# A change to a kernel

A Trainium2 kernel in Tile. Each change is traced through the code before it is run; then its result is given, and at the end why.

## The inputs

From the reference program:

~~~python
D_MODEL = 1024
BATCH = 1
SEQ = 256
DEPTH = 2
N_MIXERS = 2
PLE_DIM = 256
FFN_HIDDEN = ((8 * D_MODEL // 3 + 255) // 256) * 256
DA_HEADS = 8
DA_HEAD_DIM = D_MODEL // (2 * DA_HEADS)
Q_BLOCK = 128
NA_HEADS = 16
NA_HEAD_DIM = D_MODEL // NA_HEADS
GRID_W = 64
NA_KR = 8
NA_KC = 16
NORM_EPS = 1e-6
SUBLN_EPS = 1e-5
DEPTH_2 = 1
N_META = 16
D_MIX = D_MODEL
HEAD_DIM = 64
D_ATTN = D_MIX // 2
N_ATTN_HEADS = D_ATTN // HEAD_DIM
D_CONV = D_MIX - D_ATTN
N_CONV_GROUPS = D_CONV // HEAD_DIM
CONV_WIDTH = 3
D_FF = 4 * D_MODEL
EPS = 1e-5
NEG_INF = -1e30
D_IN_PROJ = 3 * D_ATTN + N_ATTN_HEADS + 3 * D_CONV
_drawn_inputs = setup_inputs
def setup_inputs(seed=0):
    out = dict(first_inputs(seed))
    for name, value in second_inputs(seed + 1).items():
        if name != "x":
            out[name + "_2"] = value
    return out
def setup_inputs(seed=0):
    import zlib
    import numpy as np
    out = dict(_drawn_inputs(seed))
    spreads = {}
    factors = {'norm_ple': 4.416,
     'da_lambda_k1': 8.0,
     'da_lambda_q2': 8.0,
     'out_norm_g_2': 3.834,
     'norm_mlp_g_2': 3.586,
     'final_norm_g_2': 2.697}
    for name, (base, spread) in spreads.items():
        noise = np.random.default_rng([zlib.crc32(name.encode()), seed]).standard_normal(out[name].shape)
        drawn = base * np.exp(spread * noise) if base else spread * noise
        out[name] = __import__('jax').numpy.asarray(drawn.astype(out[name].dtype))
    for name, factor in factors.items():
        out[name] = (out[name] * factor).astype(out[name].dtype)
    return out
~~~

## The kernel

This version passes the check below. Parts that the changes do not touch are left out, as marked.

~~~python
from contextlib import ExitStack
import concourse.bass as bass
import concourse.tile as tile
from concourse import mybir
from concourse._compat import with_exitstack
F32 = mybir.dt.float32
F32R = mybir.dt.float32r
AF = mybir.ActivationFunctionType
ALU = mybir.AluOpType
AX = mybir.AxisListType
PSUM = bass.MemoryType.PSUM
D = 1024
T = 256
NK = 8
FH = 2816
NFB = FH // 128
NMETA = 16
L2 = T + NMETA
NHALF = 313
RAWB = 8
HB = 5
LA = HB - 2
# ... lines 23 to 34 left out
C_ID, C_DIST, C_MASK, C_IND, NCST = 0, 128, 640, 1184, 1186
class WeightStream:
    def __init__(self, nc, W, rawp, hp):
        self.nc, self.W, self.rawp, self.hp = nc, W, rawp, hp
        self.plan = []
# ... lines 40 to 46 stand in the diff
            t = self.rawp.tile([128, 1024], F32, tag="raw", name=f"raw{j}")
            for c in range(0, 1024, 256 if j == 0 else 1024):
                e = c + (256 if j == 0 else 1024)
                self.nc.sync.dma_start(out=t[:, c:e], in_=self.W[j][:, c:e])
            self.raw[j] = t
            self.ndma += 1
# ... lines 53 to 59 stand in the diff
            for c in range(0, 1024, 256 if j == 0 else 1024):
                e = c + (256 if j == 0 else 1024)
                nc.vector.tensor_tensor(out=lo[:, c:e], in0=raw[:, c:e],
                                        in1=hi[:, c:e].bitcast(F32), op=ALU.subtract)
# ... lines 64 to 66 left out
    def hi_to(self, n):
        for j in range(self.nhi, min(n, NHALF)):
            self.load_to(j + 1)
            hi = self.hp.tile([128, 1024], F32R, tag="whi", name=f"whi{j}", bufs=HB + 1)
            for c in range(0, 1024, 256 if j == 0 else 1024):
                e = c + (256 if j == 0 else 1024)
                self.nc.scalar.copy(out=hi[:, c:e], in_=self.raw[j][:, c:e])
            self.parts[j] = hi
            self.nhi += 1
    def defer(self, fn, keep=3):
# ... lines 77 to 82 stand in the diff
    def take(self, src, n=1):
        i = len(self.plan)
        j, s = divmod(i, 8)
        assert s + n <= 8
        for q in range(n):
            name, layer, r, c = src
            self.plan.append((name, layer, r, c + 128 * q))
        if s == 0:
            self.conv_to(j + 1 + self.la)
            self.flush()
            for _ in range(min(self.pace, len(self.slow))):
                self.slow.pop(0)()
        for old in [q for q in self.parts if q < j]:
            del self.parts[old]
        hi, lo = self.parts[j]
        return hi[:, 128 * s:128 * (s + n)], lo[:, 128 * s:128 * (s + n)]
@with_exitstack
def tile_two_block_transformer(
    ctx: ExitStack,
    tc: tile.TileContext,
    W: bass.AP,
    xT: bass.AP,
    pT: bass.AP,
    metaT: bass.AP,
    vecs: bass.AP,
# ... lines 108 to 114 stand in the diff
    rawp = ctx.enter_context(tc.tile_pool(name="rawp", bufs=RAWB))
    hp = ctx.enter_context(tc.tile_pool(name="hp", bufs=HB))
    cp = ctx.enter_context(tc.tile_pool(name="cp", bufs=1))
    xp = ctx.enter_context(tc.tile_pool(name="xp", bufs=2))
    tp = ctx.enter_context(tc.tile_pool(name="tp", bufs=3))
    psp = ctx.enter_context(tc.tile_pool(name="psp", bufs=8, space=PSUM))
    ws = WeightStream(nc, W, rawp, hp)
    def mm_bank(name="mm"):
        return psp.tile([128, 512], F32, tag="ps", name=name)
    def aux_bank(name="aux"):
        return psp.tile([128, 512], F32, tag="ps", name=name)
    def tmp(tag, n=T, dt=F32, bufs=None):
        return tp.tile([128, n], dt, tag=tag, name=tag, **({"bufs": bufs} if bufs else {}))
# ... lines 128 to 142 left out
    meta = cp.tile([128, NK, NMETA], F32, name="meta")
    nc.sync.dma_start(out=meta, in_=metaT)
    ws.load_to(RAWB)
    ident = cs[:, C_ID:C_ID + 128]
    ones = cp.tile([128, 128], F32, name="ones")
    dve.memset(ones, 1.0)
    onesn = cp.tile([128, 2], F32, name="onesn")
# ... lines 150 to 152 left out
    def V(name, k=0):
        o, n = VEC[name]
        return vec[:, o + k:o + k + 1]
    def mm3(ps, w, x, start, stop):
        wh, wl = w
        xh, xl = x
# ... lines 159 to 165 stand in the diff
            banks = {m: mm_bank(f"mm{m}") for m in g}
            for k in range(nk):
# ... lines 168 to 174 stand in the diff
                    yield step
    def run(steps, hooks=None):
        for i, s in enumerate(steps):
            s()
            if hooks and i in hooks:
                hooks[i]()
    class Norm:
        def __init__(self, g, eps, last=False):
# ... lines 183 to 186 left out
        def block(self, k):
            if not self.last:
                self.x[k] = split_scaled(h[k], V(self.g, k), f"x{k}", later=True)
            self.sumsq(k)
        def sumsq(self, k):
            if k == 0:
                act.activation(out=self.acc, in_=h[k], func=AF.Square)
            else:
                sq = tmp("sq", bufs=2)
# ... lines 196 to 198 left out
        def col(self):
            ws.flush()
            self.r = col_rstd(self.acc, self.eps)
            self.dg = diag(self.r)
        def bcast(self):
            ps = bcast_mm(self.dg)
            self.rb = cp.tile([128, T], F32, tag="rb", name="rb", bufs=2)
            act.copy(out=self.rb, in_=ps[:, :T])
            return ps
        def rhs(self, k):
            return self.x[k]
    def split_scaled(src, gcol, tag, n=T, later=False):
        xh = xp.tile([128, L2], F32R, tag=f"h{tag}", name=f"h{tag}")
        xl = xp.tile([128, L2], F32R, tag=f"l{tag}", name=f"l{tag}")
        split_into(xh[:, :n], xl[:, :n], src, gcol, later)
        return xh[:, :n], xl[:, :n]
    def split_into(xh, xl, src, gcol, later=False):
# ... lines 216 to 224 left out
        ps = aux_bank("colps")
        for tb in range(2):
# ... lines 227 to 229 left out
    def rpow(m, n=2, tag="rc"):
        r = cp.tile([128, 8], F32, tag=tag, name=tag, bufs=4)
        pool.tensor_tensor(out=r[:, :n], in0=m[:, :n], in1=mhalf[:, :n], op=ALU.pow)
        return r
    def col_rstd(acc, eps):
        ms = col_ms(acc)
        m = cp.tile([128, 8], F32, tag="mc", name="mc", bufs=4)
        dve.tensor_scalar(out=m[:, :2], in0=ms, scalar1=eps, scalar2=None, op0=ALU.add)
        return rpow(m)
    def diag(r):
        dg = tmp("dg", bufs=2)
        for tb in range(2):
# ... lines 242 to 244 left out
    def bcast_mm(dg):
        ps = aux_bank("bps")
        for tb in range(2):
            s = slice(128 * tb, 128 * tb + 128)
            pe.matmul(out=ps[:, s], lhsT=ones, rhs=dg[:, s], start=True, stop=True)
        return ps
    def transpose(out, in_):
# ... lines 252 to 267 stand in the diff
            st = {}
            order = [(w, b) for b in range(NFB) for w in ("ffn_w_gate", "ffn_w_up")]
            def evict(m, ps):
                w, b = order[m]
                if w == "ffn_w_gate":
                    g1 = tmp("t1")
# ... lines 274 to 277 left out
                else:
                    hd = tmp("t3")
                    dve.tensor_tensor(out=hd, in0=ps[:, :T], in1=st.pop(b), op=ALU.mult)
                    hh = fp.tile([128, T], F32R, name=f"hh{b}")
                    hl = fp.tile([128, T], F32R, name=f"hl{b}")
                    act.copy(out=hh, in_=hd)
                    ws.defer(lambda: dve.tensor_tensor(
# ... lines 285 to 296 stand in the diff
        def evict(m, ps):
            g1 = tmp("t1")
            dve.tensor_tensor(out=g1, in0=ps[:, :T], in1=nm.rb, op=ALU.mult)
            s = tmp("t2")
            act.activation(out=s, in_=g1, func=AF.Sigmoid)
            t = tmp("t3")
            dve.tensor_tensor(out=t, in0=s, in1=proj[m], op=ALU.mult)
            dve.tensor_tensor(out=h[m], in0=h[m], in1=t, op=ALU.add)
            nxt.block(m)
# ... lines 306 to 321 stand in the diff
            nxt.block(m)
        if not late:
            return gemm_steps(NK, range(NK), lambda c: (name, layer, 128 * c),
                              lambda k: parts[k], evict)
        def steps():
            banks = {}
# ... lines 328 to 340 left out
    def take_n(it, n):
        for _ in range(n):
            s = next(it, None)
            if s is None:
                return
            s()
    def v_natural(name, nm, evict, ahead=None):
        banks = [[mm_bank(f"v{tb}{n}") for n in range(2)] for tb in range(2)]
        for k in range(NK):
            if ahead:
                ahead(k)
            xh, xl = nm.rhs(k)
            for n in range(2):
                wh, wl = ws.take((name, 0, 128 * k, 2 * D + 512 * n), 4)
                for tb in range(2):
                    s = slice(128 * tb, 128 * tb + 128)
                    ps = banks[tb][n]
                    pe.matmul(out=ps, lhsT=xh[:, s], rhs=wh, start=(k == 0), stop=False)
                    pe.matmul(out=ps, lhsT=xh[:, s], rhs=wl, start=False, stop=False)
                    pe.matmul(out=ps, lhsT=xl[:, s], rhs=wh, start=False, stop=(k == NK - 1))
            if k == (NK - 1 if ahead else 2):
# ... lines 362 to 369 stand in the diff
    def diff_attention(nm, nxt):
        with ExitStack() as es:
# ... lines 372 to 380 left out
            def evict_v(tb, n, ps):
                act.activation(out=vt[tb][:, 512 * n:512 * n + 512], in_=ps, func=AF.Copy,
                               scale=nm.r[:, tb:tb + 1])
            def ahead(k):
                if k == 0:
                    nm.block(0)
# ... lines 387 to 393 stand in the diff
            dve.tensor_tensor(out=lp, in0=vec[:, o0:o0 + 2], in1=vec[:, o0 + 2:o0 + 4], op=ALU.mult)
            lps = aux_bank("lps")
            pe.matmul(out=lps[:, :2], lhsT=ones, rhs=lp, start=True, stop=True)
            le = ap.tile([128, 2], F32, name="le", bufs=1)
            act.activation(out=le, in_=lps[:, :2], func=AF.Exp)
            lam = ap.tile([128, 1], F32, name="lam", bufs=1)
# ... lines 400 to 406 stand in the diff
                kt = ap.tile([128, T], F32, tag="k", name="k")
                def evict(m, ps):
# ... lines 409 to 415 stand in the diff
                bt = ap.tile([128, 2, T], F32, tag="bt", name="bt", bufs=2)
                act.mul(out=bt, in_=dist, mul=2.0 ** -(i + 1))
# ... lines 418 to 420 left out
                ps = [aux_bank(f"sc{m}") for m in range(2)]
# ... lines 422 to 462 left out
            def av(i):
                s = S[i]
                ps = aux_bank("av")
                for qb in range(2):
                    for kb in range(2):
                        pe.matmul(out=ps[:, 128 * qb:128 * qb + 128],
# ... lines 469 to 474 stand in the diff
                    sl = slice(128 * qb, 128 * qb + 128)
                    act.activation(out=sq[:, sl], in_=ps[:, sl], func=AF.Square,
                                   accum_out=ss[:, qb:qb + 1])
                m = ap.tile([128, 2], F32, tag="ms", name="ms")
                dve.tensor_scalar(out=m, in0=ss, scalar1=1.0 / 128, scalar2=1e-5, op0=ALU.mult,
# ... lines 480 to 493 stand in the diff
                    transpose(ps[:, sl], s["on"][:, sl])
                o[i] = split_scaled(ps[:, :T], sub8, f"x{i}")
            wo = out_proj("da_w_o", 0, o, nxt, late=True)
            H = 8
            for i in range(H):
                project(i)
# ... lines 500 to 502 left out
                    scores(i - 1)
                if i >= 2:
# ... lines 505 to 510 stand in the diff
            trans(H - 2)
# ... lines 512 to 525 stand in the diff
        with ExitStack() as es:
            ap = es.enter_context(tc.tile_pool(name="na", bufs=3))
            vt = [ap.tile([128, D], F32, name=f"v{tb}", bufs=1) for tb in range(2)]
            bv = ap.tile([128, D], F32, name="bv", bufs=1)
# ... lines 530 to 541 left out
            def evict_v(tb, n, ps):
                sl = slice(512 * n, 512 * n + 512)
# ... lines 544 to 546 left out
            S = {}
            def project(j):
                qt = ap.tile([128, T], F32, tag="q", name="q")
                kt = ap.tile([128, T], F32, tag="k", name="k")
                def evict(m, ps):
# ... lines 552 to 615 left out
            def av(j):
                s = S.pop(j)
                ps = aux_bank("av")
                for hh in range(2):
                    for kb in range(2):
                        c0 = 128 * j + 64 * hh
                        pe.matmul(out=ps[64 * hh:64 * hh + 64, :T], lhsT=vt[kb][:, c0:c0 + 64],
                                  rhs=s["aT"][hh][:, kb], start=(kb == 0), stop=(kb == 1))
# ... lines 624 to 631 stand in the diff
            for i in range(H):
                project(i)
# ... lines 634 to 646 left out
            take_n(wo, 12)
            trans(H - 1)
            take_n(wo, 4)
            av(H - 1)
            run(wo)
    class Norm2(Norm):
# ... lines 653 to 685 stand in the diff
            self.sumsq(k)
            sq = self.acc2 if k == 0 else tmp("sq2", bufs=2)
            act.activation(out=sq, in_=h[k], func=AF.Square, scale=V("nfin", k))
            if k:
                ws.defer(lambda: dve.tensor_tensor(
                    out=self.acc2, in0=self.acc2, in1=sq, op=ALU.add))
        def col(self):
            ws.flush()
            self.r = col_rstd(self.acc, self.eps)
            ms2 = col_ms(self.acc2)
            m = cp.tile([128, 8], F32, tag="mc", name="mc2", bufs=4)
            dve.tensor_tensor(out=m[:, :2], in0=ms2, in1=self.r[:, :2], op=ALU.mult)
            dve.tensor_tensor(out=m[:, :2], in0=m[:, :2], in1=self.r[:, :2], op=ALU.mult)
            dve.tensor_scalar(out=m[:, :2], in0=m[:, :2], scalar1=1e-5, scalar2=None, op0=ALU.add)
            r2 = rpow(m)
            dve.tensor_tensor(out=r2[:, :2], in0=r2[:, :2], in1=self.r[:, :2], op=ALU.mult)
            self.dg = diag(r2)
            self.dg1 = diag(self.r)
        def bcast(self):
            ps = bcast_mm(self.dg)
            act.copy(out=self.R[:, NMETA:], in_=ps[:, :T])
            ps = bcast_mm(self.dg1)
            self.rb = cp.tile([128, T], F32, tag="rb", name="rb1", bufs=2)
            act.copy(out=self.rb, in_=ps[:, :T])
    def mixer2(nm, nxt):
        with ExitStack() as es:
# ... lines 712 to 715 left out
            R8 = ap.tile([128, T], F32, name="R8", bufs=1)
            R2 = ap.tile([128, L2], F32, name="R2", bufs=1)
            cum = ap.tile([32, L2], F32, name="cum", bufs=1)
            cumq = ap.tile([128, 2, 8], F32, name="cumq", bufs=1)
            S = {j: {} for j in range(4)}
            o = {}
            QK = {"k": 512, "q": 0, "v": 1024, "f": 1536, "b": 1544, "c": 2056, "u": 2568}
            def after_bcast():
                nm.bcast()
                act.mul(out=R8, in_=nm.R[:, NMETA:], mul=-0.125)
                act.activation(out=R2, in_=nm.R, func=AF.Square)
            def gate(ps):
                def t(nm_):
# ... lines 729 to 754 stand in the diff
                    c0 = NMETA + 128 * qb
                    pe.transpose(out=ps[:, 32 * qb:32 * qb + 32], in_=cum[:, c0:c0 + 128],
                                 identity=ident[:32, :32])
                dve.tensor_copy(out=cumq, in_=ps[:, :64].rearrange("p (a b) -> p a b", a=2)[:, :, :8])
            def evict_qkv(what, j, ps):
                s = S[j]
                if what == "f":
                    gate(ps)
                elif what == "k":
                    s["k"] = ap.tile([128, L2], F32, tag="k", name="k")
# ... lines 765 to 771 stand in the diff
            def rhs_all(k):
                xh, xl = nm.x[k]
                return xh, xl
# ... lines 775 to 784 stand in the diff
                for i, (a, b) in enumerate(((16, 144), (144, 272), (0, 16))):
                    pe.transpose(out=ps[:b - a, 128 * i:128 * i + 128], in_=s["vT"][:, a:b],
                                 identity=ident)
                v = ap.tile([128, 3, 128], F32, tag="v", name="v")
                act.copy(out=v[:, :2], in_=ps[:, :256].rearrange("p (a b) -> p a b", a=2))
                act.copy(out=v[:16, 2], in_=ps[:16, 256:384])
                s["v"] = v
            def scores(j):
# ... lines 793 to 796 left out
                for hh in range(2):
# ... lines 798 to 803 left out
                    for qb in range(2):
                        nk = NMETA + 128 * (qb + 1)
# ... lines 806 to 809 left out
                    for qb in range(2):
                        nk = NMETA + 128 * (qb + 1)
# ... lines 812 to 842 left out
            def av(j):
# ... lines 844 to 861 left out
                on = ap.tile([128, 4, 64], F32, tag="on", name="on")
                dve.tensor_tensor(out=on, in0=ps[:, :T].rearrange("p (a b) -> p a b", a=4),
                                  in1=rs.to_broadcast([128, 4, 64]), op=ALU.mult)
                sq = tmp("sq", bufs=2)
                act.activation(out=sq, in_=on.rearrange("p a b -> p (a b)"), func=AF.Square)
                ss = ap.tile([128, 4], F32, tag="ss", name="ss")
                dve.tensor_reduce(out=ss, in_=sq.rearrange("p (a b) -> p a b", a=4), axis=AX.X,
                                  op=ALU.add)
                dve.tensor_scalar(out=ss, in0=ss, scalar1=1.0 / 64, scalar2=1e-5, op0=ALU.mult,
# ... lines 871 to 880 stand in the diff
                    transpose(ps[:, sl], on[:, sl])
                o[j] = split_scaled(ps[:, :T], V("ong", j), f"x{j}")
            C = {}
            def evict_conv(what, j, ps):
                if what == "c":
                    C["cu"] = ap.tile([128, L2], F32, tag="cu", name="cu")
                    dve.tensor_tensor(out=C["cu"], in0=ps[:, :L2], in1=R2, op=ALU.mult)
                elif what == "u":
# ... lines 889 to 891 left out
                    act.activation(out=y, in_=cu[:, 14:14 + T], func=AF.Copy, scale=V("cw", j))
                    for kk in (1, 2):
                        dve.scalar_tensor_tensor(out=y, in0=cu[:, 14 + kk:14 + kk + T],
                                                 scalar=V("cw", 4 * kk + j), in1=y, op0=ALU.mult,
                                                 op1=ALU.add)
                    C["y"] = y
# ... lines 898 to 904 stand in the diff
                    C[j] = (y, sq)
# ... lines 906 to 912 stand in the diff
                for tb in range(2):
                    pe.matmul(out=ps[:, 2 * tb:2 * tb + 2], lhsT=sq[:, 128 * tb:128 * tb + 128],
                              rhs=ind, start=True, stop=True)
                m = ap.tile([128, 4], F32, tag="cm", name="cm")
                dve.tensor_scalar(out=m, in0=ps[:, :4], scalar1=1e-5, scalar2=None, op0=ALU.add)
                r = ap.tile([128, 4, 1], F32, tag="cr", name="cr")
                pool.tensor_tensor(out=r[:, :, 0], in0=m, in1=mhalf[:, :4], op=ALU.pow)
                re = ap.tile([128, 4, 64], F32, tag="cre", name="cre")
                dve.tensor_copy(out=re, in_=r.to_broadcast([128, 4, 64]))
                C["re", j] = re
            def conv_out(j):
                y, _ = C.pop(j)
                re = C.pop(("re", j)).rearrange("p a b -> p (a b)")
                ps = aux_bank("cT")
                for tb in range(2):
                    sl = slice(128 * tb, 128 * tb + 128)
# ... lines 929 to 968 stand in the diff
            hid = {}
            def bc():
                ps = nm.bcast()
                act.activation(out=r2b, in_=ps[:, :T], func=AF.Square)
            for half in range(2):
                def evict(m, ps):
                    rl = tmp("t2")
                    act.activation(out=rl, in_=ps[:, :T], func=AF.Relu)
                    sq = tmp("t1")
                    dve.tensor_tensor(out=sq, in0=rl, in1=rl, op=ALU.mult)
                    hh = fp.tile([128, T], F32R, tag=f"hh{m}", name=f"hh{m}")
                    hl = fp.tile([128, T], F32R, tag=f"hl{m}", name=f"hl{m}")
                    act.copy(out=hh, in_=sq)
                    ws.defer(lambda: dve.tensor_tensor(
# ... lines 983 to 998 stand in the diff
                for m in g:
                    def step(k=k, m=m, banks=banks):
                        mm3(banks[m][:, :T], ws.take(("w_ff2_2", 0, 2048 * half + 128 * k, 128 * m)),
                            hid[k], k == 0, k == nk - 1)
# ... lines 1003 to 1008 stand in the diff
    diff_attention(n, nf)
    npl = Norm("nple0", 1e-6)
    ffn(0, nf, npl)
    n = Norm("nmix1", 1e-6)
    ple(0, npl, n)
# ... lines 1014 to 1034 stand in the diff
    c = np.zeros((128, NCST), np.float32)
    c[:, C_ID:C_ID + 128] = np.eye(128, dtype=np.float32)
    p = np.arange(128)[:, None]
    kk = np.arange(T)[None, :]
    for qb in range(2):
        c[:, C_DIST + T * qb:C_DIST + T * qb + T] = np.abs(128 * qb + p - kk)
# ... lines 1041 to 1046 left out
def _layout(inp, np):
    f = {k: np.asarray(v) for k, v in inp.items()}
    def cols(a):
# ... lines 1050 to 1082 left out
    meta = f["meta_tokens_2"].T.reshape(NK, 128, NMETA).transpose(1, 0, 2)
# ... lines 1084 to 1088 left out
    for i, (name, layer, r, c) in enumerate(plan):
# ... lines 1090 to 1098 left out
def kernel(**inputs):
    import numpy as np
    import concourse.bacc as bacc
    from concourse.bass_utils import run_bass_kernel_spmd
    lay = {k: np.ascontiguousarray(v) for k, v in _layout(inputs, np).items()}
# ... lines 1104 to 1114 stand in the diff
~~~

## The check

Each version is built for the chip and then run in the instruction-level simulator with its race detector on. The run must end, and the outputs must be finite and agree with the reference within bounds. A version can fail by a data race, a semaphore race, a deadlock, NaN or inf, wrong values, a read of memory that it has not written, or a refusal by the build. The simulator fills memory that was never written with NaN and refuses most reads of bytes that still belong to an earlier tile. Tile gives a tile its slot at its first write; tiles of one tag take their slots in the order in which the code first writes them, while other ready work may be reordered; a deadlock over slots is found when the kernel is built.

## Change 1, to the kernel above

~~~diff
--- before.py
+++ after.py
@@ -40,7 +40,7 @@
         self.raw, self.parts = {}, {}
         self.ndma = self.nconv = self.nhi = 0
         self.later, self.slow = [], []
-        self.la, self.pace = 0, 3
+        self.la, self.pace = 1, 3
     def load_to(self, n):
         while self.ndma < min(n, NHALF):
             j = self.ndma
@@ -53,7 +53,7 @@
     def conv_to(self, n):
         nc = self.nc
         for j in range(self.nconv, min(n, NHALF)):
-            self.hi_to(j + (2 if self.la else 1))
+            self.hi_to(j + (2 if self.la > 1 else 1))
             raw = self.raw.pop(j)
             hi = self.parts[j]
             lo = self.hp.tile([128, 1024], F32R, tag="wlo", name=f"wlo{j}")
@@ -77,6 +77,9 @@
         while len(self.later) > keep:
             self.later.pop(0)()
         self.later.append(fn)
+    def run_slow(self):
+        while self.slow:
+            self.slow.pop(0)()
     def flush(self):
         while self.later:
             self.later.pop(0)()
@@ -108,7 +111,7 @@
     bvb: bass.AP,
     nab: bass.AP,
     cst: bass.AP,
-    outT: bass.AP,
+    out: bass.AP,
 ):
     nc = tc.nc
     pe, act, dve, pool = nc.tensor, nc.scalar, nc.vector, nc.gpsimd
@@ -159,7 +162,7 @@
         pe.matmul(out=ps, lhsT=wh, rhs=xh, start=start, stop=False)
         pe.matmul(out=ps, lhsT=wl, rhs=xh, start=False, stop=False)
         pe.matmul(out=ps, lhsT=wh, rhs=xl, start=False, stop=stop)
-    def gemm_steps(nk, cols, src, rhs, evict, first=4, n=T):
+    def gemm_steps(nk, cols, src, rhs, evict, first=2, n=lambda m: T):
         nm = len(cols)
         groups = [list(range(min(first, nm)))] + [[m] for m in range(first, nm)]
         for g in groups:
@@ -168,7 +171,10 @@
                 for m in g:
                     def step(k=k, m=m, banks=banks):
                         name, layer, c = src(cols[m])
-                        mm3(banks[m][:, :n], ws.take((name, layer, 128 * k, c)), rhs(k),
+                        x = rhs(k)
+                        if n(m) == T:
+                            x = tuple(a[:, -T:] for a in x)
+                        mm3(banks[m][:, :n(m)], ws.take((name, layer, 128 * k, c)), x,
                             k == 0, k == nk - 1)
                         if k == nk - 1:
                             evict(m, banks[m])
@@ -252,16 +258,20 @@
         k = in_.shape[0]
         pe.transpose(out=out, in_=in_, identity=ident[:k, :k])
     proj = [cp.tile([128, T], F32, name=f"proj{k}") for k in range(NK)]
-    def ple_proj(i):
+    pparts = {}
+    def ple_prep(i):
         ph = tp.tile([128, 2, T], F32R, tag="ph", name="ph", bufs=1)
         pl = tp.tile([128, 2, T], F32R, tag="pl", name="pl", bufs=1)
         act.copy(out=ph, in_=pin[:, i])
         dve.tensor_tensor(out=pl, in0=pin[:, i], in1=ph.bitcast(F32), op=ALU.subtract)
+        pparts[i] = ph, pl
+    def ple_proj(i):
+        ph, pl = pparts[i]
         def evict(m, ps):
             act.copy(out=proj[m], in_=ps[:, :T])
         return gemm_steps(2, range(8), lambda c: ("ple_w_proj", i, 128 * c),
                           lambda k: (ph[:, k], pl[:, k]), evict, first=1)
-    def ffn(i, nm, nxt):
+    def ffn(i, nm, nxt, mid=()):
         with ExitStack() as es:
             fp = es.enter_context(tc.tile_pool(name=f"ffn{i}", bufs=1))
             hid = {}
@@ -285,12 +295,14 @@
                         out=hl, in0=hd, in1=hh.bitcast(F32), op=ALU.subtract))
                     hid[b] = (hh, hl)
             run(gemm_steps(NK, order, lambda c: (c[0], i, 128 * c[1]), nm.rhs, evict),
-                {9: nm.col, 19: nm.bcast})
+                {9: nm.col, 13: nm.bcast})
             def evict2(m, ps):
                 t = tmp("t1")
                 dve.tensor_tensor(out=t, in0=ps[:, :T], in1=nm.rb, op=ALU.mult)
                 dve.tensor_tensor(out=h[m], in0=h[m], in1=t, op=ALU.add)
                 nxt.block(m)
+                if m < len(mid):
+                    mid[m]()
             run(gemm_steps(NFB, range(NK), lambda c: ("ffn_w_down", i, 128 * c),
                            lambda k: hid[k], evict2))
     def ple(i, nm, nxt):
@@ -306,16 +318,16 @@
         gate = gemm_steps(NK, range(NK), lambda c: ("ple_w_gate", i, 128 * c), nm.rhs, evict)
         pj = ple_proj(i) if i else iter(())
         take_n(pj, 4)
-        take_n(gate, 10)
+        take_n(gate, 9)
         nm.col()
         take_n(pj, 2)
-        take_n(gate, 10)
+        take_n(gate, 4)
         nm.bcast()
-        take_n(pj, 2)
-        take_n(gate, 12)
-        for _ in range(4):
+        take_n(gate, 3)
+        for _ in range(5):
             take_n(pj, 2)
             take_n(gate, 8)
+        run(gate)
     def out_proj(name, layer, parts, nxt, late=False):
         def evict(m, ps):
             dve.tensor_tensor(out=h[m], in0=ps[:, :T], in1=h[m], op=ALU.add)
@@ -362,8 +374,6 @@
                 nm.col()
             if k == 4 and not ahead:
                 nm.bcast()
-        if ahead:
-            nm.bcast()
         for tb in range(2):
             for n in range(2):
                 evict(tb, n, banks[tb][n])
@@ -387,7 +397,7 @@
                 ws.flush()
                 if k + 1 < NK:
                     nm.block(k + 1)
-                ws.la = min(LA, k)
+                ws.la = min(LA, max(1, k))
             v_natural("da_w_qkv", nm, evict_v, ahead)
             o0 = VEC["lam"][0]
             lp = ap.tile([128, 2], F32, name="lp", bufs=1)
@@ -400,7 +410,9 @@
             dve.tensor_scalar(out=lam, in0=le[:, 0:1], scalar1=le[:, 1:2], scalar2=lam_init,
                               op0=ALU.subtract, op1=ALU.add)
             rb8 = ap.tile([128, T], F32, name="rb8", bufs=1)
-            act.mul(out=rb8, in_=nm.rb, mul=-0.125)
+            def bc():
+                nm.bcast()
+                act.mul(out=rb8, in_=nm.rb, mul=-0.125)
             S = {}
             def project(i):
                 qt = ap.tile([128, T], F32, tag="q", name="q")
@@ -409,7 +421,7 @@
                     dve.tensor_tensor(out=(qt, kt)[m], in0=ps[:, :T], in1=(rb8, nm.rb)[m],
                                       op=ALU.mult)
                 run(gemm_steps(NK, range(2), lambda c: ("da_w_qkv", 0, D * c + 128 * i), nm.rhs,
-                               evict, first=1))
+                               evict, first=1), None if i else {4: bc})
                 S[i] = dict(q=qt, k=kt)
             def scores(i):
                 s = S[i]
@@ -469,6 +481,10 @@
                                   lhsT=s["aT"][:, kb, 128 * qb:128 * qb + 128],
                                   rhs=vt[kb][:, 128 * i:128 * i + 128],
                                   start=(kb == 0), stop=(kb == 1))
+                s["av"] = ps
+            def av_norm(i):
+                s = S[i]
+                ps = s["av"]
                 ss = ap.tile([128, 2], F32, tag="ss", name="ss")
                 sq = tmp("sq", bufs=2)
                 for qb in range(2):
@@ -480,14 +496,17 @@
                                   op1=ALU.add)
                 r = rpow(m)
                 on = ap.tile([128, T], F32, tag="on", name="on", bufs=2)
-                for qb in range(2):
-                    sl = slice(128 * qb, 128 * qb + 128)
-                    dve.tensor_scalar(out=on[:, sl], in0=ps[:, sl], scalar1=r[:, qb:qb + 1],
-                                      scalar2=None, op0=ALU.mult)
+                def scale():
+                    for qb in range(2):
+                        sl = slice(128 * qb, 128 * qb + 128)
+                        dve.tensor_scalar(out=on[:, sl], in0=ps[:, sl], scalar1=r[:, qb:qb + 1],
+                                          scalar2=None, op0=ALU.mult)
+                ws.defer(scale)
                 s["on"] = on
             o = {}
             def outT_(i):
                 s = S.pop(i)
+                ws.flush()
                 ps = aux_bank("oT")
                 for qb in range(2):
                     sl = slice(128 * qb, 128 * qb + 128)
@@ -505,6 +524,8 @@
                     av(i - 2)
                 if i >= 1:
                     combine(i - 1)
+                if i >= 2:
+                    av_norm(i - 2)
                 if i >= 3:
                     outT_(i - 3)
             take_n(wo, 16)
@@ -512,14 +533,15 @@
             scores(H - 1)
             av(H - 2)
             combine(H - 1)
+            av_norm(H - 2)
             outT_(H - 3)
-            take_n(wo, 4)
+            take_n(wo, 6)
             outT_(H - 2)
-            take_n(wo, 4)
             trans(H - 1)
-            take_n(wo, 4)
+            take_n(wo, 2)
             av(H - 1)
-            take_n(wo, 7)
+            av_norm(H - 1)
+            take_n(wo, 11)
             outT_(H - 1)
             run(wo)
     def nbr_attention(nm, nxt):
@@ -624,8 +646,8 @@
                 xh = xp.tile([128, L2], F32R, tag=f"hx{j}", name=f"hx{j}")
                 xl = xp.tile([128, L2], F32R, tag=f"lx{j}", name=f"lx{j}")
                 act.copy(out=xh[:, :T], in_=ps[:, :T])
-                dve.tensor_tensor(out=xl[:, :T], in0=ps[:, :T], in1=xh[:, :T].bitcast(F32),
-                                  op=ALU.subtract)
+                ws.defer(lambda: dve.tensor_tensor(
+                    out=xl[:, :T], in0=ps[:, :T], in1=xh[:, :T].bitcast(F32), op=ALU.subtract))
                 o[j] = (xh[:, :T], xl[:, :T])
             wo = out_proj("na_w_o", 0, o, nxt, late=True)
             H = 8
@@ -653,33 +675,37 @@
         def __init__(self):
             super().__init__("nfin", 1e-6)
             self.acc2 = tmp("acc2", bufs=1)
+        def prep0(self):
             self.gg = cp.tile([128, NK], F32, name="gg")
             o1, o2 = VEC["nfin"][0], VEC["nmix2"][0]
             dve.tensor_tensor(out=self.gg, in0=vec[:, o1:o1 + NK], in1=vec[:, o2:o2 + NK],
                               op=ALU.mult)
+            self.accm = tmp("accm", 128, bufs=1)
+            dve.memset(self.accm, 0.0)
+            mq = tmp("mq", 128, bufs=1)
+            act.activation(out=mq, in_=meta.rearrange("p k t -> p (k t)"), func=AF.Square)
+            dve.tensor_reduce(out=self.accm[:, :NMETA],
+                              in_=mq.rearrange("p (k t) -> p t k", k=NK), axis=AX.X, op=ALU.add)
+        def prep1(self):
+            ps = aux_bank("colm")
+            pe.matmul(out=ps[:, :2], lhsT=self.accm, rhs=onesn, start=True, stop=True)
+            m = cp.tile([128, 8], F32, tag="mc", name="mcm", bufs=4)
+            dve.tensor_scalar(out=m[:, :1], in0=ps[:, 0:1], scalar1=1e-5, scalar2=None, op0=ALU.add)
+            r = rpow(m, 1)
+            self.dgm = tmp("dgm", 128, bufs=1)
+            ws.defer(lambda: dve.tensor_scalar(out=self.dgm, in0=ident, scalar1=r[:, 0:1],
+                                               scalar2=None, op0=ALU.mult))
+        def prep2(self):
+            ps = aux_bank("bm")
+            pe.matmul(out=ps[:, :128], lhsT=ones, rhs=self.dgm, start=True, stop=True)
+            self.R = cp.tile([128, L2], F32, name="R")
+            act.copy(out=self.R[:, :NMETA], in_=ps[:, :NMETA])
+        def prep3(self):
             for k in range(NK):
                 xh = xp.tile([128, L2], F32R, tag=f"hx{k}", name=f"hx{k}")
                 xl = xp.tile([128, L2], F32R, tag=f"lx{k}", name=f"lx{k}")
                 split_into(xh[:, :NMETA], xl[:, :NMETA], meta[:, k], V("nmix2", k))
                 self.x[k] = (xh, xl)
-            accm = tmp("accm", 128, bufs=1)
-            dve.memset(accm, 0.0)
-            mq = tmp("mq", 128, bufs=1)
-            act.activation(out=mq, in_=meta.rearrange("p k t -> p (k t)"), func=AF.Square)
-            dve.tensor_reduce(out=accm[:, :NMETA], in_=mq.rearrange("p (k t) -> p t k", k=NK),
-                              axis=AX.X, op=ALU.add)
-            ps = aux_bank("colm")
-            pe.matmul(out=ps[:, :2], lhsT=accm, rhs=onesn, start=True, stop=True)
-            m = cp.tile([128, 8], F32, tag="mc", name="mcm", bufs=4)
-            dve.tensor_scalar(out=m[:, :1], in0=ps[:, 0:1], scalar1=1e-5, scalar2=None, op0=ALU.add)
-            r = rpow(m, 1)
-            dg = tmp("dg", bufs=2)
-            dve.tensor_scalar(out=dg[:, :128], in0=ident, scalar1=r[:, 0:1], scalar2=None,
-                              op0=ALU.mult)
-            ps = aux_bank("bm")
-            pe.matmul(out=ps[:, :128], lhsT=ones, rhs=dg[:, :128], start=True, stop=True)
-            self.R = cp.tile([128, L2], F32, name="R")
-            act.copy(out=self.R[:, :NMETA], in_=ps[:, :NMETA])
         def block(self, k):
             xh, xl = self.x[k]
             split_into(xh[:, NMETA:], xl[:, NMETA:], h[k], self.gg[:, k:k + 1], later=True)
@@ -729,26 +755,28 @@
                     return ap.tile([32, L2], F32, tag=nm_, name=nm_, bufs=1)
                 z, e, w, w2, acc = t("fz"), t("fe"), t("fw"), t("fw2"), t("facc")
                 dve.tensor_tensor(out=z, in0=ps[:32, :L2], in1=nm.R[:32], op=ALU.mult)
-                dve.tensor_scalar(out=z, in0=z, scalar1=V("bf")[:32], scalar2=None, op0=ALU.add)
-                dve.tensor_scalar(out=e, in0=z, scalar1=-1.0, scalar2=None, op0=ALU.mult)
-                dve.tensor_tensor(out=e, in0=e, in1=z, op=ALU.min)
-                act.activation(out=e, in_=e, func=AF.Exp)
-                dve.tensor_scalar(out=w, in0=e, scalar1=2.0, scalar2=None, op0=ALU.add)
-                dve.reciprocal(out=w, in_=w)
-                dve.tensor_tensor(out=w, in0=w, in1=e, op=ALU.mult)
-                dve.tensor_tensor(out=w2, in0=w, in1=w, op=ALU.mult)
-                dve.tensor_scalar(out=acc, in0=w2, scalar1=1.0 / 15, scalar2=1.0 / 13,
-                                  op0=ALU.mult, op1=ALU.add)
-                for c in (11, 9, 7, 5, 3, 1):
-                    dve.tensor_tensor(out=acc, in0=acc, in1=w2, op=ALU.mult)
-                    dve.tensor_scalar(out=acc, in0=acc, scalar1=1.0 / c, scalar2=None, op0=ALU.add)
-                dve.scalar_tensor_tensor(out=acc, in0=acc, scalar=2.0, in1=w, op0=ALU.mult,
-                                         op1=ALU.mult)
-                dve.scalar_tensor_tensor(out=acc, in0=z, scalar=0.0, in1=acc, op0=ALU.min,
-                                         op1=ALU.subtract)
-                dve.memset(w, 1.0)
-                dve.tensor_tensor_scan(out=cum, data0=w, data1=acc, initial=0.0, op0=ALU.mult,
-                                       op1=ALU.add)
+                def stt(out, in0, scalar, in1, op0, op1):
+                    ws.slow.append(lambda: dve.scalar_tensor_tensor(
+                        out=out, in0=in0, scalar=scalar, in1=in1, op0=op0, op1=op1))
+                def ts(out, in0, scalar, op):
+                    ws.slow.append(lambda: dve.tensor_scalar(
+                        out=out, in0=in0, scalar1=scalar, scalar2=None, op0=op))
+                ts(z, z, V("bf")[:32], ALU.add)
+                stt(e, z, -1.0, z, ALU.mult, ALU.min)
+                ws.slow.append(lambda: act.activation(out=e, in_=e, func=AF.Exp))
+                ts(w, e, 2.0, ALU.add)
+                ws.slow.append(lambda: dve.reciprocal(out=w, in_=w))
+                stt(w, w, 1.0, e, ALU.mult, ALU.mult)
+                stt(w2, w, 1.0, w, ALU.mult, ALU.mult)
+                ts(acc, w2, 1.0 / 15, ALU.mult)
+                for c in (13, 11, 9, 7, 5, 3):
+                    stt(acc, acc, 1.0 / c, w2, ALU.add, ALU.mult)
+                stt(acc, acc, 1.0, w, ALU.add, ALU.mult)
+                ts(acc, acc, 2.0, ALU.mult)
+                stt(acc, z, 0.0, acc, ALU.min, ALU.subtract)
+                ws.slow.append(lambda: dve.memset(w, 1.0))
+                ws.slow.append(lambda: dve.tensor_tensor_scan(
+                    out=cum, data0=w, data1=acc, initial=0.0, op0=ALU.mult, op1=ALU.add))
             def cum_cols():
                 ps = aux_bank("cq")
                 for qb in range(2):
@@ -765,7 +793,7 @@
                     dve.tensor_tensor(out=s["k"], in0=ps[:, :L2], in1=nm.R, op=ALU.mult)
                 elif what == "q":
                     s["q"] = ap.tile([128, T], F32, tag="q", name="q")
-                    dve.tensor_tensor(out=s["q"], in0=ps[:, NMETA:L2], in1=R8, op=ALU.mult)
+                    dve.tensor_tensor(out=s["q"], in0=ps[:, :T], in1=R8, op=ALU.mult)
                 else:
                     s["vT"] = ap.tile([128, L2], F32, tag="vT", name="vT")
                     dve.tensor_tensor(out=s["vT"], in0=ps[:, :L2], in1=nm.R, op=ALU.mult)
@@ -775,10 +803,12 @@
             def src(c):
                 what, j = c
                 return ("w_in_2", 0, (QK[what] + 128 * j) if what != "f" else -1)
+            def width(items):
+                return lambda m: T if items[m][0] in ("q", "b") else L2
             def project(items, first, hooks=None):
                 run(gemm_steps(NK, items, src, rhs_all,
                                lambda m, ps: evict_qkv(items[m][0], items[m][1], ps),
-                               first=first, n=L2), hooks)
+                               first=first, n=width(items)), hooks)
             def v_trans(j):
                 s = S[j]
                 ps = aux_bank("vt")
@@ -871,10 +901,12 @@
                                   op1=ALU.add)
                 r = ap.tile([128, 4, 1], F32, tag="rr", name="rr")
                 pool.tensor_tensor(out=r[:, :, 0], in0=ss, in1=mhalf[:, :4], op=ALU.pow)
-                dve.tensor_tensor(out=on, in0=on, in1=r.to_broadcast([128, 4, 64]), op=ALU.mult)
+                ws.defer(lambda: dve.tensor_tensor(out=on, in0=on, in1=r.to_broadcast([128, 4, 64]),
+                                                   op=ALU.mult))
                 s["on"] = on
             def out_trans(j):
                 on = S[j]["on"].rearrange("p a b -> p (a b)")
+                ws.flush()
                 ps = aux_bank("oT")
                 for qb in range(2):
                     sl = slice(128 * qb, 128 * qb + 128)
@@ -898,7 +930,7 @@
                 else:
                     y = C["y"]
                     bR = tmp("t1")
-                    dve.tensor_tensor(out=bR, in0=ps[:, NMETA:L2], in1=nm.R[:, NMETA:], op=ALU.mult)
+                    dve.tensor_tensor(out=bR, in0=ps[:, :T], in1=nm.R[:, NMETA:], op=ALU.mult)
                     dve.tensor_tensor(out=y, in0=y, in1=bR, op=ALU.mult)
                     sq = tmp("sq", bufs=2)
                     act.activation(out=sq, in_=y, func=AF.Square)
@@ -906,7 +938,7 @@
             def conv(j, mid=None):
                 items = [("c", j), ("u", j), ("b", j)]
                 run(gemm_steps(NK, items, src, rhs_all,
-                               lambda m, ps: evict_conv(items[m][0], j, ps), first=1, n=L2), mid)
+                               lambda m, ps: evict_conv(items[m][0], j, ps), first=1, n=width(items)), mid)
             def conv_norm(j):
                 y, sq = C[j]
                 ps = aux_bank("cg")
@@ -929,40 +961,46 @@
                     transpose(ps[:, sl], re[:, sl])
                 dve.tensor_tensor(out=y, in0=y, in1=ps[:, :T], op=ALU.mult)
                 o[4 + j] = split_scaled(y, V("ong", 4 + j), f"x{4 + j}")
-            project([("f", 0), ("k", 0), ("q", 0), ("v", 0)], 4, {9: nm.col, 21: after_bcast})
+            def kqv(j):
+                return [("k", j), ("q", j), ("v", j)]
+            project([("f", 0)] + kqv(0), 2, {9: nm.col, 13: after_bcast})
             for k in range(NK):
-                dve.scalar_tensor_tensor(out=h[k], in0=h[k], scalar=V("nfin", k), in1=nm.rb,
-                                         op0=ALU.mult, op1=ALU.mult)
-            project([("k", 1), ("q", 1), ("v", 1)], 1, {7: lambda: v_trans(0)})
+                ws.slow.append(lambda k=k: dve.scalar_tensor_tensor(
+                    out=h[k], in0=h[k], scalar=V("nfin", k), in1=nm.rb, op0=ALU.mult,
+                    op1=ALU.mult))
+            conv(0, {7: lambda: v_trans(0)})
+            project(kqv(1), 1)
+            ws.run_slow()
             cum_cols()
             scores(0)
-            project([("k", 2), ("q", 2), ("v", 2)], 1, {7: lambda: v_trans(1)})
+            project(kqv(2), 1, {3: lambda: conv_norm(0), 7: lambda: v_trans(1),
+                                15: lambda: conv_out(0)})
             trans(0)
             scores(1)
             av(0)
-            project([("k", 3), ("q", 3), ("v", 3)], 1, {7: lambda: v_trans(2)})
+            project(kqv(3), 1, {7: lambda: v_trans(2)})
             out_trans(0)
             trans(1)
             scores(2)
             av(1)
-            conv(0, {7: lambda: v_trans(3)})
+            conv(1, {7: lambda: v_trans(3)})
             out_trans(1)
             trans(2)
             scores(3)
             av(2)
-            conv(1, {7: lambda: conv_norm(0), 15: lambda: conv_out(0)})
+            conv(2, {7: lambda: conv_norm(1), 15: lambda: conv_out(1)})
             out_trans(2)
             trans(3)
-            conv(2, {1: lambda: av(3), 7: lambda: conv_norm(1), 11: lambda: out_trans(3),
-                     15: lambda: conv_out(1)})
-            conv(3, {7: lambda: conv_norm(2), 15: lambda: conv_out(2)})
-            wo = out_proj("w_out_2", 0, o, nxt)
+            conv(3, {1: lambda: av(3), 7: lambda: conv_norm(2), 11: lambda: out_trans(3),
+                     15: lambda: conv_out(2)})
+            wo = out_proj("w_out_2", 0, o, nxt, late=True)
             take_n(wo, 6)
             conv_norm(3)
             take_n(wo, 8)
             conv_out(3)
             run(wo)
-    def ff2(nm, nxt):
+    def ff2(nm, nxt, late):
+        LATE = [16 * m + 10 for m in range(2, NK)]
         with ExitStack() as es:
             fp = es.enter_context(tc.tile_pool(name="ff", bufs=1))
             r2b = fp.tile([128, T], F32, name="r2b")
@@ -983,16 +1021,16 @@
                         out=hl, in0=sq, in1=hh.bitcast(F32), op=ALU.subtract), 1)
                     hid[m] = (hh, hl)
                 run(gemm_steps(NK, range(16), lambda c: ("w_ff1_2", 0, 2048 * half + 128 * c),
-                               nm.rhs, evict), None if half else {9: nm.col, 19: bc})
+                               nm.rhs, evict), None if half else {9: nm.col, 13: bc})
                 def evict2(m, ps):
                     t = tmp("t1")
                     dve.tensor_tensor(out=t, in0=ps[:, :T], in1=r2b, op=ALU.mult)
                     dve.tensor_tensor(out=h[m], in0=h[m], in1=t, op=ALU.add)
                     if half:
-                        nxt.block(m)
-                run(gemm_steps2(16, half, hid, evict2))
+                        nxt(m)
+                run(gemm_steps2(16, half, hid, evict2), {k: late for k in LATE} if half else None)
     def gemm_steps2(nk, half, hid, evict):
-        groups = [list(range(4))] + [[m] for m in range(4, NK)]
+        groups = [[0, 1]] + [[m] for m in range(2, NK)]
         for g in groups:
             banks = {m: mm_bank(f"mm{m}") for m in g}
             for k in range(nk):
@@ -1003,6 +1041,7 @@
                         if k == nk - 1:
                             evict(m, banks[m])
                     yield step
+    ple_prep(0)
     run(ple_proj(0))
     n = Norm("nmix0", 1e-6)
     nf = Norm("nffn0", 1e-6)
@@ -1014,21 +1053,50 @@
     nf = Norm("nffn1", 1e-6)
     nbr_attention(n, nf)
     npl = Norm("nple1", 1e-6)
-    ffn(1, nf, npl)
     n2 = Norm2()
+    ffn(1, nf, npl, (n2.prep0, lambda: ple_prep(1), n2.prep1, n2.prep2, n2.prep3))
     ple(1, npl, n2)
     nm = Norm("nmlp2", 1e-5)
     mixer2(n2, nm)
-    fin = Norm("nfin2", 1e-5, last=True)
-    ff2(nm, fin)
+    acc = tmp("acc", bufs=2)
+    obanks = {}
+    hg, sqs = {}, {}
+    def last_block(k):
+        if k == 0:
+            obanks.update({(tb, n): mm_bank(f"o{tb}{n}") for tb in range(2) for n in range(2)})
+        hg[k] = tmp("t2")
+        act.activation(out=hg[k], in_=h[k], func=AF.Copy, scale=V("nfin2", k))
+        sqs[k] = acc if k == 0 else tmp("sq", bufs=2)
+        act.activation(out=sqs[k], in_=h[k], func=AF.Square)
+        if 0 < k < NK - 1:
+            ws.defer(lambda: dve.tensor_tensor(out=acc, in0=acc, in1=sqs[k], op=ALU.add))
+    def last_trans():
+        for k in sorted(hg):
+            t = hg.pop(k)
+            for tb in range(2):
+                transpose(obanks[tb, k // 4][:, 128 * (k % 4):128 * (k % 4) + 128],
+                          t[:, 128 * tb:128 * tb + 128])
+    ff2(nm, last_block, last_trans)
     ws.flush()
-    fin.col()
-    fin.bcast()
-    for k in range(NK):
-        y = tmp("t1")
-        dve.scalar_tensor_tensor(out=y, in0=h[k], scalar=V("nfin2", k), in1=fin.rb, op0=ALU.mult,
-                                 op1=ALU.mult)
-        nc.sync.dma_start(out=outT[k], in_=y)
+    ps = mm_bank("colps")
+    for tb in range(2):
+        s = slice(128 * tb, 128 * tb + 128)
+        c = ps[:, 2 * tb:2 * tb + 2]
+        pe.matmul(out=c, lhsT=acc[:, s], rhs=onesn, start=True, stop=False)
+        pe.matmul(out=c, lhsT=sqs[NK - 1][:, s], rhs=onesn, start=False, stop=True)
+    last_trans()
+    m = cp.tile([128, 8], F32, tag="mc", name="mc", bufs=4)
+    dve.tensor_scalar(out=m[:, :2], in0=ps[:, 0:4:2], scalar1=1e-5, scalar2=None, op0=ALU.add)
+    r = rpow(m)
+    for tb in range(2):
+        for n in range(2):
+            y = rawp.tile([128, 512], F32, tag="raw", name="y")
+            if n:
+                dve.tensor_scalar(out=y, in0=obanks[tb, n], scalar1=r[:, tb:tb + 1], scalar2=None,
+                                  op0=ALU.mult)
+            else:
+                act.activation(out=y, in_=obanks[tb, n], func=AF.Copy, scale=r[:, tb:tb + 1])
+            nc.sync.dma_start(out=out[128 * tb:128 * tb + 128, 512 * n:512 * n + 512], in_=y)
     assert len(ws.plan) == 8 * NHALF, len(ws.plan)
     return ws.plan
 def _consts(np):
@@ -1104,11 +1172,10 @@
     nc = bacc.Bacc("TRN2", target_bir_lowering=False, num_devices=1)
     shapes = [("W", (NHALF, 128, 1024))] + [(k, v.shape) for k, v in lay.items()]
     args = [nc.dram_tensor(f"in_{k}", s, F32, kind="ExternalInput").ap() for k, s in shapes]
-    args.append(nc.dram_tensor("out_0", (NK, 128, T), F32, kind="ExternalOutput").ap())
+    args.append(nc.dram_tensor("out_0", (T, D), F32, kind="ExternalOutput").ap())
     with tile.TileContext(nc) as tc:
         plan = tile_two_block_transformer(tc, *args)
     arrays = {f"in_{k}": v for k, v in lay.items()}
     arrays["in_W"] = _weights(inputs, plan, np)
     r = run_bass_kernel_spmd(nc, [arrays], core_ids=[0])
-    o = r.results[0]["out_0"]
-    return np.ascontiguousarray(o.reshape(D, T).T).reshape(1, T, D)
+    return r.results[0]["out_0"].reshape(1, T, D)
~~~

### Trace

1. The diff in order.
 - Stream: `la` starts at 1; `conv_to` tests `la > 1`; `run_slow` is new; `outT` becomes `out`.
 - `gemm_steps`: `first` 4 to 2 (tag `ps`, 8 banks), `n` becomes a function, rhs cut by `a[:, -T:]`.
 - `ple_prep` split off; `ffn` gains `mid`; bcast hooks move from 19 to 13; `ple` is repaced.
 - `v_natural` loses its bcast, now in `bc`; `av_norm` split off, scaling deferred; `wo` counts change; nbr `xl` deferred.
 - `Norm2`: prep0 to prep3, tile `dgm`.
 - `gate` on `ws.slow`; widths per column; deferred `on`; `conv` reordered; `late=True`.
 - End: `last_block`, `last_trans`, four `obanks`, `y` in tag `raw`, out (256, 1024).

2. Stream slots. At j with la=1, `conv_to(j+2)` holds two `wlo` of 5, and `hi_to` reaches j+1, two `whi` of 6. With la=3, lo covers j..j+3 (4 of 5) and hi j..j+4 (5 of 6). `min(LA, max(1, k))` never exceeds 3.

3. Does any eviction read `rb` before it exists? With first=2 and nk=8, group 0 is steps 0..15, and evictions fall at 14 and 15. `{9: nm.col, 13: nm.bcast}` runs after step 13. In `ple`, 9 gate steps, col, 4 more, bcast, then 3: eviction 14 is in the last three. For i=1, pj has done 6 steps by then, so proj 0..2 exist; each loop trip adds one before the gate evicts m=2..6, and 6+5·2=16 completes pj. Gate is 16+40=56, and `run(gate)` does the last 8.

4. Is a deferred low part read before it is issued? Up to four functions stay pending, the latest being x6 and x7. Any eight takes contain an s == 0 and so a `flush`; x6 is first read at step 12, x7 at 14. `ws.take` is evaluated before `mm3` issues its matmuls, so the flush precedes the read. In `ffn`, hid[21] is read at step 42; in `gemm_steps2`, hid[15] at 30. Both are late enough.

5. Rhs slices. A width-256 operand cut by `-T:` is whole. In `mixer2` the 272-wide tiles give 16..271, matching `ps[:, :T]` for q and `nm.R[:, NMETA:]` for b. f, k, v, c and u keep 272, and their 16 meta columns come from `prep3`. The slice itself is an ordinary Python one; no printed line limits it.

6. `prep` order inside `ffn(1)`. Evictions m=0..4 call prep0, ple_prep, prep1, prep2, prep3, 22 steps apart. `dgm` is written by a deferred lambda in prep1; 22 takes flush it before prep2's matmul. Tags `hx5..hx7` are now first written by n2 before npl, reversing the order. Two slots: the attention's parts and nf.x5 held them; both finished their reads before the down projection, so n2 and npl get one each. `mixer2` parts later take npl's slot, nm's blocks take n2's. `ph` has bufs=1, but its earlier readers ended in `ple_proj(0)`.

7. Moved bcast in `diff_attention`. `evict_v` needs `nm.r`, set by `nm.col` at k=7. `nm.rb` is first read by `bc`'s own `act.mul` at hook 4, and `rb8` by project(0)'s eviction at step 7, after hook 4. No printed reader comes earlier.

8. `av_norm`. Does the deferred `scale` reach `on` before the transpose? `outT_` calls `ws.flush()` first. Live `on` tiles while on(i-2) is written: on(i-3) and on(i-2), two of two. The av bank is released by that scale, which needs only ACT, Pool and DVE work already issued, so no PE cycle arises. For `wo`, 16, 6, 2, 11 totals 35 before outT_(7), the same total as 16+4+4+4+7. The inside of `late` is left out. The passing code took all 35 before o[7] existed, and its first 20 before outT_(6); the new code takes 22 there. With five columns per k, step 21 is k=4; with four, k=5; o[5] exists. Both fit, though the deciding lines are unseen.

9. Nbr `xl`. The lambda holds function locals. o[7]'s deferral follows 32 steps of `wo`, and if the 35-step prefix holds, its first read is 3 takes off; a flush comes first, since the take of step 32 has s == 0.

10. `gate` arithmetic. e=min(-z,z); w=e/(2+e); acc=w2/15, then (acc+1/c)·w2 for 13..3, (acc+1)·w, times 2, min(z,0)-acc: the former polynomial. Nineteen operations queue and keep order, `memset(w)` after w's last read. Eight h scalings follow; `run_slow` empties the list before `cum_cols` reads `cum`, and no printed line reads h in between. Lambdas bind through arguments or k=k.

11. Reordered convs. conv(0)'s `sq` waits for `conv_norm(0)` at step 3 of project 2; the next printed `sq` is in av(0), after it. For conv(1), av(2) adds a second `sq`, two slots of two. With y(j+1) evicted at step 15 before `conv_out(j)`, two y tiles overlap, as they did in the old conv(1). `on` is scaled by a flush, at the latest the one in `out_trans`, before transposing. o[4..6] exist before `wo` starts, and o[7] after 14 steps, below the 35-step prefix.

12. The end. Half 1 evicts m=0,1 at steps 30,31 and m at 16m+15; LATE is 42, 58, ..., 122. So at most two `hg` wait, in three `t2` slots. k=7 is transposed by the final `last_trans`. First writes: obanks[.,0] at 42, obanks[.,1] at 90; four held plus a current mm bank and `colps` stay under eight. Does `start=True` hurt an open sum? In `colps`, tb=0's pair ends before tb=1 clears the bank's bits; the Trainium skill's PSUM page says only bits are cleared and data stays. Transposes never accumulate. So values survive.

13. Sum of squares: k=0 writes acc, 1..6 are deferred and flushed, and k=7 enters as the second matmul; none is counted twice. `ps[:, 0:4:2]` reads one column per token half. `obanks[tb, k // 4]` at 128·(k % 4) gives column 128k+p, matching the output slice; all 512 columns are written. `y`, 512 wide, fits tag `raw`. ACT and DVE read different banks.

14. Space: the new tile `dgm` is 512 bytes per partition; no total can be formed.

15. Weighing: no place led to a failure. The riskiest access is the late transposes into the long-held `obanks`, closed by the eight-bank count and the LATE steps following each eviction. Residual risk lies in the unseen `late` body and space. The forecast is that the version passes.

Verdict before the run: it passes the check (chance of passing: 85 in 100).

### Result

The version passed the check.

## Why change 1 passed

A near version read memory that it had not written, or went out of bounds:

~~~text
RuntimeError: Attempt to read data for sbuf tensor R_8002 (id: 1345) accessed memory that's partially uninitialized
~~~

From that version to this one:

~~~diff
--- before.py
+++ after.py
@@ -964,5 +964,5 @@
             def kqv(j):
                 return [("k", j), ("q", j), ("v", j)]
-            project([("f", 0)] + kqv(0), 2, {9: nm.col, 14: after_bcast})
+            project([("f", 0)] + kqv(0), 2, {9: nm.col, 13: after_bcast})
             for k in range(NK):
                 ws.slow.append(lambda k=k: dve.scalar_tensor_tensor(
~~~

The place most easily broken is the hook index in `project([("f", 0)] + kqv(0), 2, {9: nm.col, 13: after_bcast})`. With `first=2` and eight k steps, the opening group holds f and k in steps 0 to 15, so f's last step is 14. That step calls `evict`, hence `gate`, whose first instruction reads `in1=nm.R[:32]` at once. Only the later operations were put on `ws.slow`.

`run` executes `s()` and only then `hooks[i]()`. With 13, `after_bcast` writes `self.R[:, NMETA:]` before step 14 issues the read. With 14, the read comes first in the program, with the last 256 columns of R unwritten. `prep2` had already filled columns 0 to 15, which fits the message: tensor `R_8002` is "partially uninitialized". The message names the tensor but not the reading instruction; `gate` is the likely one, since 13 against 14 is the only difference and k's eviction comes at 15.

In the earlier kernel, four columns in the first group put f's eviction at step 28, after hook 21. The rule comes from the code's order of step and hook; the message confirms it.

On a chip. No chip run of this version is shown, and a pass in the simulator leaves that open.

The trace in hindsight. The forecast was right. Step 3 supplied the deciding count: evictions at 14 and 15, hook after 13. It asked only about `rb`, though, and never followed `after_bcast` to `gate`'s read of `nm.R`; the closing step named `obanks` as the main risk instead.

Step 6 is false in "22 steps apart": evictions 0 and 1 fall at steps 42 and 43, one step apart; the next three, at 65, 87 and 109, are 22 apart. The `dgm` interval from 65 to 87 still contains a flush. Step 10 skips the `Exp` between its e and its w, and its last sentence is too narrow: the Exp, reciprocal, memset and scan lambdas bind enclosing locals, which are not rebound.

Steps 8, 9 and 11 leaned on a 35-step prefix of the left-out `late` body, inferred from the earlier kernel's pass. Step 13's neighbour, step 12, says "Transposes never accumulate", wider than the Trainium skill, which says so of 1- and 2-byte transposes. The pass settles, for the simulator, the doubts about `late` and space.

To carry over. When a change shrinks the first column group and moves a hook, recompute the step of the first eviction, and check that the hook, which runs after its own step, writes everything that eviction reads at once.
